# A change to a kernel

A Trainium2 kernel in raw Bass. Each change is traced through the code before it is run; then its result is given, and at the end why.

## The inputs

From the reference program:

~~~python
D_MODEL = 1024
BATCH = 1
SEQ = 1024
DEPTH = 2
HEAD_DIM = 64
POOL_WIDTH = D_MODEL // 4
POOL_WINDOWS = (2, 4, 8, 16)
N_POOL_GROUPS = len(POOL_WINDOWS)
POOL_GC = POOL_WIDTH // N_POOL_GROUPS
ATTN_WIDTH = D_MODEL - POOL_WIDTH
N_ATTN_HEADS = ATTN_WIDTH // HEAD_DIM
DIL_PATTERNS = ((128, 1), (512, 4), (2048, 16))
HEADS_PER_PATTERN = N_ATTN_HEADS // len(DIL_PATTERNS)
ROT_DIM = HEAD_DIM // 4
ROPE_THETA = 500000.0
BLK = 128
D_FF = 4 * D_MODEL
PLE_DIM = 256
EPS = 1e-6
DEPTH_2 = 1
ATT_HEAD_DIM = 64
D_ATT = D_MODEL // 2
N_ATT_HEADS = D_ATT // ATT_HEAD_DIM
D_CONV = D_MODEL // 2
N_CONV_GROUPS = 8
CONV_WIDTH = 31
Q_BLOCK = 128
LN_EPS = 1e-5
GATE_INIT_STD = 0.02
DEEPNORM_ALPHA = (2 * DEPTH_2) ** 0.25
DEEPNORM_BETA = (8 * DEPTH_2) ** -0.25
IN_WIDTHS = (D_ATT, D_ATT, D_ATT, D_ATT, D_CONV, D_CONV, D_CONV, D_MODEL, D_MODEL)
D_IN = sum(IN_WIDTHS)
_first_inputs = second_inputs
_narrow_inputs = second_inputs
_drawn_inputs = setup_inputs
def setup_inputs(seed=0):
    out = dict(first_inputs(seed))
    for name, value in second_inputs(seed + 1).items():
        if name != "x":
            out[name + "_2"] = value
    return out
def setup_inputs(seed=0):
    import zlib
    import numpy as np
    out = dict(_drawn_inputs(seed))
    spreads = {}
    factors = {'norm1': 4.762,
     'pool_scale': 5.034,
     'norm3': 200.0,
     'norm2': 8.0,
     'p': 4.289,
     'w_gate': 6.149,
     'w_ple': 4.282}
    for name, (base, spread) in spreads.items():
        noise = np.random.default_rng([zlib.crc32(name.encode()), seed]).standard_normal(out[name].shape)
        drawn = base * np.exp(spread * noise) if base else spread * noise
        out[name] = __import__('jax').numpy.asarray(drawn.astype(out[name].dtype))
    for name, factor in factors.items():
        out[name] = (out[name] * factor).astype(out[name].dtype)
    return out
~~~

## The kernel

This version passes the check below. Parts that the changes do not touch are left out, as marked.

~~~python
import math
import numpy as np
import concourse.bass as bass
from concourse import mybir
F32 = mybir.dt.float32
F32R = mybir.dt.float32r
I32 = mybir.dt.int32
ALU = mybir.AluOpType
ACT = mybir.ActivationFunctionType
P = 128
KC = 8
S = 1024
HALF = 512
ROUND = 12582912.0
TWO_PI = 2.0 * math.pi
PI_A = 6.28125
PI_B = float(np.float32(np.round((TWO_PI - PI_A) * 2 ** 20) / 2 ** 20))
PI_C = float(np.float32(TWO_PI - PI_A - PI_B))
BIG = 1.0e30
DEPTH = 2
PART_A, PART_B, FFN, GATE, PANELS = 20, 28, 36, 100, 108
BLOCKS, UP = 8, 4
# ... lines 23 to 25 left out
HALVES = 2 * FFN + 4 * KC
GATE_AT = 2 * FFN
# ... lines 28 to 30 left out
def half_no(l, n, hf, ple=0):
# ... lines 32 to 34 left out
        m = 2 * n + hf
    else:
# ... lines 37 to 42 stand in the diff
A11, A12, A22, S1, S2, S3, S4 = "A11", "A12", "A22", "S1", "S2", "S3", "S4"
B11, T2, T1, T3, B21, B22, T4 = range(7)
PRODUCTS = [(A11, B11, 0), (S2, T2, 1), (S1, T1, 2), (S3, T3, 3), (A12, B21, 0), (S4, B22, 2), (A22, T4, 3)]
U2, U4, C22, C11, C12, C21, DRAINS = range(7)
# ... lines 47 to 53 left out
def drain_no(l, b, r, k):
    return 32 * (BLOCKS * l + b) + (2 * r + up_order(r).index(k) if r < UP else 2 * UP + DRAINS * (r - UP) + k)
def ffn_use(b, r, k):
    return 24 * b + (2 * r + up_order(r).index(k) if r < UP else 2 * UP + 4 * (r - UP) + k)
def use_drained(l, use):
    b, i = divmod(use, 24)
    if i < 2 * UP:
        return 32 * (BLOCKS * l + b) + i + 1
    j, k = divmod(i - 2 * UP, 4)
    return drain_no(l, b, UP + j, (C11, U2, C12, C21)[k]) + 1
# ... lines 64 to 69 left out
def hid_no(table, l, b, x, i):
    return len(table) * (BLOCKS * l + b) + table.index((x, i))
# ... lines 72 to 79 stand in the diff
    def put(m, k, *job):
# ... lines 81 to 93 stand in the diff
        put(m0, 4, "turn_v", unit, 1)
        for s in range(STEPS + 2):
            put(m0 + 1 + s // 2, 2 + 4 * (s % 2), "step", unit, s)
    for c in range(2):
        for hf in range(2):
            put(26 + c, 0 + 4 * hf, "pool", c, hf)
    put(28, 3, "stat_in", 0)
    put(29, 4, "shares", 0)
    for hf in range(2):
# ... lines 103 to 112 left out
    for hf in range(2):
# ... lines 114 to 117 left out
        at[m].sort(key=lambda x: x[0])
    return at
WEAVE = weave()
SIDE_KINDS = ("stat", "turn_v", "pool", "turn_w", "spread", "stat2", "turn_p", "stat3")
SIDE = [job for m in sorted(WEAVE) for _, job in WEAVE[m] if job[0] in SIDE_KINDS]
ROOTS = ("stat", "stat2", "stat3")
SIDE_AT = {job: i for i, job in enumerate(SIDE)}
# ... lines 125 to 148 stand in the diff
    return Y_FIRST + l * (Y_ALL - 64) + (kind if kind == Y_HN2 else kind - 64) + at
def y_no(l, kind, i, hf):
    at = HN3_ORDER.index((i, hf)) if kind == Y_HN3 else 2 * i + hf
    return Y_FIRST + l * Y_ALL + kind + at
def y_hid(l, b, r, hf):
    return Y_FIRST + l * Y_ALL + Y_HID + 2 * UP * b + 2 * r + up_order(r).index(hf)
# ... lines 155 to 165 left out
ROUNDS = [(qb, part, min(HALF, P * (qb + 1) - HALF * part)) for qb in range(8) for part in range(1 + qb // 4)]
TURN_LAG, MEET_LAG = 2, 3
STEPS2 = len(ROUNDS) + MEET_LAG
def weave2():
    at = {}
    def put(m, k, *job):
        at.setdefault(m, []).append((k, job))
# ... lines 173 to 213 left out
def two_blocks(nc, x, p, positions, norm1, w_in, pool_w, pool_scale, w_out, norm2, w_up, w_down,
# ... lines 215 to 222 left out
    def place(name, shape, dt=F32, at=None):
        size = 4 * int(np.prod(shape[1:]))
        offset = cursor[0] if at is None else at
        if at is None:
            cursor[0] += -(-size // 32) * 32
        return nc.alloc_sbuf_tensor_at(name, shape, dt, offset=offset)
    TILE = 4 * S
    at_h = cursor[0]
    h = place("h", [P, KC, S])
    at_P = cursor[0]
    P_hi = place("P_hi", [P, KC, S], F32R)
    P_lo = place("P_lo", [P, KC, S], F32R)
    at_Q = cursor[0]
# ... lines 236 to 238 left out
    w_hi = place("w_hi", [P, 2, KC, P], F32R)
    at_w_lo = cursor[0]
    w_lo = place("w_lo", [P, 2, KC, P], F32R)
    at_rstd = cursor[0]
    rstd = place("rstd", [P, S])
    at_sumsq = cursor[0]
    sumsq = place("sumsq", [P, S])
    at_ple = cursor[0]
    ple_raw = place("ple_raw", [P, 2, P])
    ple_hi = place("ple_hi", [P, 2, P], F32R)
    ple_lo = place("ple_lo", [P, 2, P], F32R)
    at_tmp = cursor[0]
    tmp = place("tmp", [P, HALF])
    at_spare = cursor[0]
    p_raw = place("p_raw", [P, 4, 256])
    s_half = place("s_half", [P, HALF])
    ident = place("ident", [P, P])
    ones = place("ones", [P, P])
    at_mask = cursor[0]
    mask = place("mask", [P, 2, P])
    pool_bd = place("pool_bd", [P, 2, P])
# ... lines 260 to 266 stand in the diff
    taps = place("taps", [P, 4, TAPS])
    conv_par = place("conv_par", [P, 3, 4])
    proj_bias = place("proj_bias", [P, KC])
    neg_mean = place("neg_mean", [P, 8])
    deviation = place("deviation", [P, 8])
# ... lines 272 to 302 left out
    hid_hi = [place(f"hid_hi{x}", [P, 2, HALF], F32R, at=at_P + x * TILE) for x in range(7)]
    hid_lo = [place(f"hid_lo{x}", [P, 2, HALF], F32R, at=at_P + (7 + x) * TILE) for x in range(7)]
    hid_sums = [place(f"hid_sums{x}", [P, 2, HALF], at=at_P + (7 + x) * TILE) for x in range(7)]
    w_sums = place("w_sums", [P, 2, KC, P], at=at_w_lo)
    at_row1 = (at_spare, at_P + 14 * TILE)
    at_a22 = (at_P + 15 * TILE + 2048, at_P + 15 * TILE)
    row1_hi = [place(f"row1_hi{i}", [P, 4, P], F32R, at=at_row1[i]) for i in range(2)]
# ... lines 310 to 320 stand in the diff
    at_rope = at_ple
    pair_at = [[at_P, at_P + TILE, at_P + 2 * TILE], [at_P + 3 * TILE, at_P + 8 * TILE, at_P + 9 * TILE]]
# ... lines 323 to 325 left out
    att2 = place("att2", [P, 4, S], at=at_P + 4 * TILE)
# ... lines 327 to 352 left out
    ring = [nc.alloc_psum_tensor(f"ring{i}", [P, S], F32) for i in range(2)]
    aux = [nc.alloc_psum_tensor(f"aux{i}", [P, S], F32) for i in range(2)]
    bank = [(ring + aux)[b // 2][:, HALF * (b % 2):HALF * (b % 2) + HALF] for b in range(8)]
    side, scores, turned, attend_bank = bank[3], bank[4:6], bank[6], bank[7]
    squares = bank[4:6]
    score_bank, turn_banks, meet_bank = aux[0][:].rearrange("p (e n) -> p e n", e=2), (bank[6], bank[3]), bank[7]
    x_banks = bank[6:8]
    y_banks = bank[4:8] + bank[0:4]
    ffn_banks = bank[6:8] + bank[0:3]
    h_d = nc.dram_tensor("h_scratch", (DEPTH, KC, P, S), F32, kind="Internal").ap()
    stats_d = nc.dram_tensor("stats_scratch", (DEPTH, 2, S, GROUPS, 4), F32, kind="Internal").ap()
    rope_d = nc.dram_tensor("rope_scratch", (4, 8, S), F32, kind="Internal").ap()
    sem = nc.alloc_semaphore
    x_loaded = [[sem(f"x_loaded{hf}{i}") for i in range(4)] for hf in range(2)]
    table_loaded = sem("table_loaded")
# ... lines 368 to 374 left out
    tables_stored = sem("tables_stored")
    rope_loaded = sem("rope_loaded")
    rows_swapped = sem("rows_swapped")
    spilled = [sem(f"spilled{k}") for k in range(KC)]
# ... lines 379 to 384 left out
    eps_made = sem("eps_made")
# ... lines 386 to 390 left out
    mix_done = sem("mix_done")
    rope_set = sem("rope_set")
# ... lines 393 to 399 stand in the diff
    drained = sem("drained")
# ... lines 401 to 409 left out
    side_done = sem("side_done")
# ... lines 411 to 422 stand in the diff
    probs_taken = sem("probs_taken")
# ... lines 424 to 427 left out
    table_step = sem("table_step")
    half_free = sem("half_free")
    summed = sem("summed")
    rstd_ready = sem("rstd_ready")
    source_ready = sem("source_ready")
# ... lines 433 to 512 left out
    def half_cols(hf):
        return slice(hf * HALF, hf * HALF + HALF)
# ... lines 515 to 627 left out
        for hf in range(2):
# ... lines 629 to 702 left out
        for hf in range(2):
# ... lines 704 to 707 left out
    def _(pool):
# ... lines 709 to 739 left out
        def split_pair(n):
# ... lines 741 to 759 left out
            g.tensor_tensor(w_lo[:, slot], w_sums[:, slot], w_hi[:, slot].bitcast(F32), ALU.subtract).then_inc(w_ready, 1)
        def split_ple(l, f):
            at = l * KC + f
            pool.wait_ge(ple_raw_loaded, 16 * (at + 1))
            if f:
                pool.wait_ge(half_done, half_no(l, GATE + f - 1, 1, 1) + 1)
            else:
                pool.wait_ge(drained, drain_no(l, BLOCKS - 1, 2 * UP - 1, U2) + 1)
# ... lines 768 to 773 stand in the diff
            pool.wait_ge(mix_step, mix_count)
        def window(dst, src, w, part=slice(0, P)):
            g.tensor_tensor(dst[part, 0:w], src[part, 0:w], ones[part, 0:w], ALU.mult).then_inc(mix_step, 1)
            mixed()
            g.tensor_tensor(dst[part, w:S], src[part, w:S], src[part, 0:S - w], ALU.add).then_inc(mix_step, 1)
# ... lines 779 to 781 left out
        def mixing(l, i):
# ... lines 783 to 794 left out
            elif i == 2:
                g.tensor_tensor(pool_u[:, 0], a, pool_u[:, 0], ALU.subtract).then_inc(mix_done, 1)
# ... lines 797 to 802 left out
            else:
                g.tensor_tensor(pool_u[:, 1], a, pool_u[:, 1], ALU.subtract).then_inc(mix_done, 1)
# ... lines 805 to 810 stand in the diff
        def attention_consts(l):
            if l:
                pool.wait_ge(side_done, side_no(l - 1, "turn_p", 1, 1) + 1)
# ... lines 814 to 823 left out
            g.tensor_tensor(sel[:], sel_made[:], one.broadcast_to([P, GROUPS, P]), ALU.mult).then_inc(sel_step, 1)
# ... lines 825 to 831 left out
        g.affine_select(out=mask[:, 0], in_=mask[:, 0], compare_op=ALU.is_ge, fill=-BIG, base=0, pattern=[[1, P]], channel_multiplier=-1).then_inc(const_step, 1)
# ... lines 833 to 846 stand in the diff
                g.memset(small[64 * e:64 * e + 64, 1 + c:2 + c], 1.0 / w).then_inc(const_step, 1)
                for t in range(16):
                    g.memset(first16[64 * e:64 * e + 64, c, t:t + 1], 1.0 / min(t + 1, w)).then_inc(const_step, 1)
                const_settled(17)
# ... lines 851 to 856 stand in the diff
                    split(l * PANELS + n)
                if n == 1:
                    prepare(l)
                if n == 2:
# ... lines 861 to 866 stand in the diff
            nonlocal hi_made
            slot, at = n % 2, (chunks_of(n) + 1) // 2
            ks = slice(0, at) if part == 0 else slice(at, chunks_of(n))
            width = ks.stop - ks.start
            if part == 0:
                pool.wait_ge(raw_loaded[slot], raw_count(n))
                pool.wait_ge(half_done, half2_no(n - 2 - ALL, 1) + 1)
            g.tensor_tensor(w_hi[:, slot, ks], w_raw[:, slot, ks], one.broadcast_to([P, width, P]), ALU.mult).then_inc(w_hi_ready, 1)
# ... lines 875 to 951 left out
    def _(pe):
        t = nc.tensor
        def triple(o, wh, wl, xh, xl, first, last):
            t.matmul(o, wh, xh, start=first, stop=False)
            t.matmul(o, wh, xl, start=False, stop=False)
            return t.matmul(o, wl, xh, start=False, stop=last)
        def operand(l, n, k, hf):
# ... lines 959 to 961 left out
            elif n < PART_B:
# ... lines 963 to 965 left out
                else:
                    i = (c - 2) // 2
                    hi, lo, at = shared_hi[0][:, i, cols], shared_lo[0][:, i, cols], source_no(l, SHARED0, i, hf)
                first = n == PART_A
            elif n < FFN:
                hi, lo, at, first = shared_hi[1][:, k, cols], shared_lo[1][:, k, cols], source_no(l, SHARED1, k, hf), n == PART_B
            elif n < GATE:
                hi, lo, at, first = Q_hi[:, k, cols], Q_lo[:, k, cols], source_no(l, HN2, k, hf), n == FFN
            else:
                hi, lo, at, first = Q_hi[:, k, cols], Q_lo[:, k, cols], source_no(l, HN3, k, hf), n == GATE
# ... lines 976 to 978 left out
        def side_starts(l, *job):
# ... lines 980 to 984 left out
            if kind in ROOTS:
                pe.wait_ge(rooted, stat_no(l, ROOTS.index(kind), *args) + 1)
            elif kind == "turn_v":
                pe.wait_ge(v_taken, v_no(l, *args) + 1)
            elif kind == "pool":
                pe.wait_ge(source_ready, source_no(l, POOLED, *args) + 1)
            elif kind == "turn_w":
                pe.wait_ge(rows_lo_ready, 2 * (2 * l + args[0]) + args[1] + 1)
# ... lines 993 to 1003 stand in the diff
            pe.wait_ge(half_free, half_no(l, 4 + 3 * unit, 1) + 1)
            for j in range(4):
                mm = t.transpose(side[:, j * P:j * P + P], v_feat[:, (4 * b + j) * P:(4 * b + j) * P + P], ident[:])
            mm.then_inc(side_done, 1)
        def attention_step(l, unit, s):
            g, buf = unit % GROUPS, unit % 2
            if s >= 2:
# ... lines 1011 to 1015 left out
                for e in range(2):
                    rows = slice(64 * e, 64 * e + 64)
                    for b, jj in enumerate(blocks):
                        mm = t.matmul(attend_bank[rows, 0:P], v_t[buf][:, jj, rows],
                                      probs_t[:, e, b * P:b * P + P], start=(b == 0), stop=(b == len(blocks) - 1))
                mm.then_inc(attended, 1)
            if 1 <= s <= STEPS:
# ... lines 1023 to 1026 left out
                for e in range(2):
                    for b in range(2 if has_prev(g, j) else 1):
                        mm = t.transpose(turned[:, 256 * e + b * P:256 * e + b * P + P], probs[:, j % 2, e, b * P:b * P + P], ident[:])
# ... lines 1030 to 1049 left out
        def turn_w(l, c, hf):
            side_starts(l, "turn_w", c, hf)
            pe.wait_ge(share_step, 8 * (2 * l + c) + 8)
            for j in range(4):
                mm = t.transpose(side[0:6, j * P:j * P + P], weights[:, 4 * hf + j].rearrange("p g e -> p (g e)"), ident[:])
# ... lines 1055 to 1062 left out
        def turn_p(l, c, hf):
            side_starts(l, "turn_p", c, hf)
            pe.wait_ge(p_loaded, 16 * (2 * l + hf + 1))
            for b in range(4):
                mm = t.transpose(side[:, b * P:b * P + P], p_raw[:, b, c * P:c * P + P], ident[:])
            mm.then_inc(side_done, 1)
        def woven(l, m, k):
            for at, job in WEAVE.get(m, ()):
                if at != k:
# ... lines 1072 to 1080 stand in the diff
                    sum_features(l, args[0], max(sum_no(l, Y_HN3, i, args[0]) for i in range(KC)) + 1, *job)
                elif kind == "turn_v":
# ... lines 1083 to 1091 left out
                elif kind == "turn_p":
                    turn_p(l, *args)
        def turn_x(i):
# ... lines 1095 to 1121 stand in the diff
                if l == 0 and n == 1 and hf == 0:
                    turn_x(KC + k)
        def use_starts(l, use):
            if use >= 5:
                pe.wait_ge(drained, use_drained(l, use - 5))
# ... lines 1127 to 1132 left out
        def half_up(l, b, r, hf):
            n = FFN + 2 * UP * b + r
            g, begins = l * PANELS + n, hf == up_order(r)[0]
            slot, to = g % 2, use_starts(l, ffn_use(b, r, hf))
            for k in range(KC):
                if begins and k in (0, KC // 2):
                    pe.wait_ge(w_ready, 2 * g + 1 + k // (KC // 2))
                hi, lo = operand(l, n, k, hf)
                mm = triple(to, w_hi[:, slot, k], w_lo[:, slot, k], hi, lo, k == 0, k == KC - 1)
# ... lines 1142 to 1145 left out
        def pair_down(l, b, j):
            r = UP + j
            g = l * PANELS + FFN + 2 * UP * b + r
            slot, nth, buf = g % 2, pair_no(g), pair_no(g) % 2
# ... lines 1150 to 1153 left out
            for k, (w, x, at) in enumerate(PRODUCTS):
# ... lines 1155 to 1165 left out
                for i in range(2):
# ... lines 1167 to 1170 left out
                    t.matmul(to[at], wh, xl, start=False, stop=False, skip_group_check=True)
                    mm = t.matmul(to[at], wl, xh, start=False, stop=(i == 1), skip_group_check=True)
# ... lines 1173 to 1186 stand in the diff
            turn_x(i)
        pe.wait_ge(eps_made, 1)
        for l in range(DEPTH):
# ... lines 1190 to 1238 left out
        def score(c, r):
# ... lines 1240 to 1245 left out
            for e in range(2):
                rows = slice(64 * e, 64 * e + 64)
                mm = t.matmul(score_bank[:, e, 0:n], q2[buf][rows, qb * P:qb * P + P], k2[buf][rows, first:first + n], start=True, stop=True)
            mm.then_inc(z_scored, 1)
        def woven2(m2, k):
            for at, job in WEAVE2.get(m2, ()):
# ... lines 1252 to 1258 left out
                else:
                    c, u = args
                    if meets_after(u) is not None:
                        meet(c, meets_after(u))
                    if TURN_LAG <= u < len(ROUNDS) + TURN_LAG:
                        turn_weights(c, u - TURN_LAG)
                    if u < len(ROUNDS):
# ... lines 1266 to 1272 stand in the diff
            for k in range(KC):
                if hf == 0 and k in (0, KC // 2):
                    pe.wait_ge(w_ready, 2 * (ALL + m) + 1 + k // (KC // 2))
                if m == 0:
                    pe.wait_ge(source_ready, source_no(DEPTH - 1, HN1, k, hf) + 1)
                src_hi, src_lo = (P_hi, P_lo) if m < QKV else (Q_hi, Q_lo)
                mm = triple(bank[no % 3], w_hi[:, slot, k], w_lo[:, slot, k], src_hi[:, k, cols], src_lo[:, k, cols], k == 0, k == KC - 1)
                if k == KC - 1:
                    mm.then_inc(half_done, 1)
# ... lines 1282 to 1287 left out
        def panel2(m, src_hi, src_lo, ready, kc=KC):
            slot, nth = m % 2, m - G_ATT
# ... lines 1290 to 1348 left out
        for nh in range(2):
            for k in range(4):
                for b in range(8):
# ... lines 1352 to 1355 left out
                    mm = add_rows(b, k)
                if k % 2:
                    mm.then_inc(rows_passed, 1)
            for b in range(8):
                for k in range(4, KC):
                    if b == 0:
                        rows_ready(nh, k)
                    mm = add_rows(b, k, k == KC - 1)
                mm.then_inc(y_summed, 1)
    @block.scalar
# ... lines 1366 to 1374 stand in the diff
                return
            l, at = divmod(before - Y_FIRST, Y_ALL)
            if before < Y_FIRST:
                act.wait_ge(summed, before + 1)
            elif Y_HID <= at < Y_HN3:
                b, i = divmod(at - Y_HID, 2 * UP)
# ... lines 1381 to 1389 left out
        def square(k, hf, y):
            square_starts(y)
            a.activation(squares[y % 2], h[:, k, half_cols(hf)], ACT.Square).then_inc(squared, 1)
        def upper(dst, gain, k, hf):
            cols = half_cols(hf)
            a.activation(dst[:, k, cols], h[:, k, cols], ACT.Copy, scale=gain[:, k:k + 1]).then_inc(hi_ready, 1)
        def root(l, hf, *job):
            cols = half_cols(hf)
            act.wait_ge(side_done, side_no(l, *job) + 1)
            if job[0] == "stat" and l:
# ... lines 1400 to 1426 stand in the diff
                act.wait_ge(spilled[4 + 3 * unit], 16 * (l + 1))
            a.activation(v_t[unit % 2][:, 4 * b:4 * b + 4].rearrange("p j c -> p (j c)"), side, ACT.Copy).then_inc(v_taken, 1)
        def attention_step(l, unit, s):
            c, g = divmod(unit, GROUPS)
# ... lines 1431 to 1465 left out
        def share_exp(l, c):
            act.wait_ge(share_step, 8 * (2 * l + c) + 3)
            a.activation(share[:], share[:], ACT.Exp, scale=SCALE).then_inc(shares_exped, 1)
        def take_rows(l, c, hf):
            act.wait_ge(side_done, side_no(l, "turn_w", c, hf) + 1)
            a.activation(rows_hi[0:6, :], side[0:6, :], ACT.Copy).then_inc(rows_hi_ready, 1)
        def take_shared(l, c, hf, g):
            act.wait_ge(shared, 6 * (2 * l + c) + 3 * hf + g + 1)
# ... lines 1474 to 1485 stand in the diff
                    attention_step(l, *args)
# ... lines 1487 to 1598 left out
        for hf in range(2):
# ... lines 1600 to 1701 left out
    def _(dve):
        v = nc.vector
        at_table = 0
        def table_settled():
# ... lines 1706 to 1730 stand in the diff
            if k == 0 if first is None else first:
                v.tensor_copy(sumsq[:, cols], squares[y % 2]).then_inc(summed, 1)
            else:
                dve.wait_ge(summed, no)
                v.tensor_tensor(sumsq[:, cols], squares[y % 2], sumsq[:, cols], ALU.add).then_inc(summed, 1)
        def lower(hi, lo, gain, k, hf, no):
            cols = half_cols(hf)
            dve.wait_ge(hi_ready, no + 1)
# ... lines 1739 to 1757 stand in the diff
            v.reciprocal(rstd[:, cols], rstd[:, cols]).then_inc(rstd_ready, 1)
        def scale_rope(l, hf):
# ... lines 1760 to 1763 left out
            v.tensor_tensor(rope_c[:, cols], rope_c[:, cols], rstd[:, cols], ALU.mult).then_inc(roped, 1)
            v.tensor_tensor(rope_s[:, cols], rope_s[:, cols], rstd[:, cols], ALU.mult).then_inc(roped, 1)
# ... lines 1766 to 1841 left out
        def lower_rows(l, c, hf):
            at = 2 * (2 * l + c) + hf
            dve.wait_ge(rows_hi_ready, at + 1)
            v.tensor_tensor(rows_lo[0:6, :], side[0:6, :], rows_hi[0:6, :].bitcast(F32), ALU.subtract).then_inc(rows_lo_ready, 1)
        def weigh(l, c, hf, g):
            cols, at = half_cols(hf), 6 * (2 * l + c) + 3 * hf + g
            no = source_no(l, SHARED1 if c else SHARED0, g, hf)
# ... lines 1849 to 1851 left out
            v.tensor_tensor(attn[c][:, g, cols], side, attn[c][:, g, cols], ALU.mult).then_inc(shared, 1)
# ... lines 1853 to 1862 stand in the diff
                if kind == "stat":
# ... lines 1864 to 1866 left out
                elif kind == "stat3":
# ... lines 1868 to 1877 left out
                elif kind == "turn_w":
# ... lines 1879 to 1886 stand in the diff
            y, i, square_bank, other = y_hid(l, b, r, hf), r % 2, squares[y_hid(l, b, r, hf) % 2], squares[1 - y_hid(l, b, r, hf) % 2]
# ... lines 1888 to 1891 left out
            def lower_of(x, source):
                dve.wait_ge(hid_high, hid_no(HID_HIGHS, l, b, x, i) + 1)
                v.tensor_tensor(hid_lo[x][:, i], source, hid_hi[x][:, i].bitcast(F32), ALU.subtract).then_inc(hid_ready, 1)
# ... lines 1895 to 1977 left out
        def add_to(l, n, hf, dst, old):
            no = half_no(l, n, hf)
            dve.wait_ge(half_done, no + 1)
            v.tensor_tensor(dst, bank[no % 3], old, ALU.add).then_inc(half_free, 1)
        for l in range(DEPTH):
            for hf in range(2):
# ... lines 1984 to 1989 stand in the diff
                unit, i = divmod(n - 2, 3)
# ... lines 1991 to 2025 left out
            for f in range(KC):
                for hf in range(2):
                    no, cols, at = half_no(l, GATE + f, hf), half_cols(hf), 2 * KC * l + 2 * f + hf
                    woven(l, no - l * HALVES)
                    dve.wait_ge(rstd_ready, stat_no(l, 2, hf) + 1)
# ... lines 2031 to 2040 stand in the diff
                    for k in (f,) if f < 6 else (6, 7) if f == 7 else ():
                        lower(P_hi, P_lo, norm1_gain(l + 1), k, hf, source_no(l, HN1, k, hf))
        def low_part2(lo, hi, src, source):
            dve.wait_ge(hi2_ready, source + 1)
            v.tensor_tensor(lo, src, hi.bitcast(F32), ALU.subtract).then_inc(source2_ready, 1)
# ... lines 2046 to 2070 left out
        for hf in range(2):
# ... lines 2072 to 2161 left out
        def ln_settled(wait=True):
# ... lines 2163 to 2269 left out
    arrays, args = {}, []
# ... lines 2271 to 2275 left out
    args.append(nc.dram_tensor("rates", (P, 1), F32, kind="ExternalInput").ap())
# ... lines 2277 to 2280 left out
~~~

## The check

Each version is built for the chip and then run in the instruction-level simulator with its race detector on. The run must end, and the outputs must be finite and agree with the reference within bounds. A version can fail by a data race, a semaphore race, a deadlock, NaN or inf, wrong values, a read of memory that it has not written, or a refusal by the build. The simulator fills memory that was never written with NaN and refuses most reads of bytes that still belong to an earlier tile. The race detector takes semaphore waits and drains, with what follows from them, as order. Queue order serves between TensorE's matmuls and transposes, except in the row-tile case below; on another engine it does not order a compute instruction's write after an earlier compute instruction's read, whatever the distance. It also counts as data races, when nothing orders them, two engines on one PSUM bank and 32-partition quadrant, reads included; two matmuls from different row tiles of one tiling mode into one bank and quadrant; and two Pool instructions in which different Q7 cores both read or both write the same 16 partitions, the cores being counted from each operand's start partition. A wait on an engine's compute instruction covers its earlier compute instructions. Most reads of SBUF or PSUM bytes last written under another tensor's name are refused, padding included.

## Change 1, to the kernel above

~~~diff
--- before.py
+++ after.py
@@ -37,6 +37,16 @@
         assert n >= GATE
         m = GATE_AT + 4 * (n - GATE) + 2 * hf + ple
     return l * HALVES + m
+def half_bank_no(no):
+    l, m = divmod(no, HALVES)
+    if l < DEPTH and m >= GATE_AT:
+        return (6, 7, 0, 1, 2)[(24 * BLOCKS + m - GATE_AT) % 5]
+    return no % 3
+def half_before(no):
+    l, m = divmod(no, HALVES)
+    if l < DEPTH and GATE_AT <= m < GATE_AT + 5:
+        return None
+    return max((n for n in range(max(no - 8, 0), no) if half_bank_no(n) == half_bank_no(no)), default=None)
 def panel_end(g):
     l, n = divmod(g, PANELS)
     return half_no(l, n, 1) + 1
@@ -72,8 +82,7 @@
 HN3_ORDER = [(0, 0), (1, 0), (2, 0), (3, 0), (0, 1), (4, 0), (5, 0), (6, 0), (7, 0)] + [(k, 1) for k in range(1, 8)]
 HN3_WITHIN = {0: [], 1: HN3_ORDER[0:2], 2: HN3_ORDER[2:5], 3: HN3_ORDER[5:8]}
 HN3_AFTER = HN3_ORDER[8:9]
-HN3_BETWEEN = {("turn_p", 0, 0): HN3_ORDER[9:10], ("turn_p", 1, 0): HN3_ORDER[10:13], ("stat3", 0): HN3_ORDER[13:16]}
-ENDED = HN3_ORDER[:9] + [(0, -1)] + HN3_ORDER[9:10] + [(1, -1)] + HN3_ORDER[10:]
+HN3_BETWEEN = {("turn_p", 0, 0): HN3_ORDER[9:10], ("turn_p", 1, 0): HN3_ORDER[10:16]}
 STEPS = 8
 def weave():
     at = {}
@@ -81,13 +90,13 @@
         at.setdefault(m, []).append((k, job))
     def put_a(u, *job):
         put(2 * PART_A + u // len(CHUNKS_A), u % len(CHUNKS_A), *job)
-    put(1, 1, "stat", 0)
-    put(3, 1, "stat", 1)
+    put(1, 3, "stat", 0)
+    put(3, 4, "stat", 1)
     for hf in range(2):
         put(UP_AT[hf], 7, "stat2", hf)
         put(GATE_AT + 2 * hf, 7, "stat3", hf)
         for c in range(2):
-            put(GATE_AT + 2 * hf, (1, 5, 3, 5)[2 * hf + c], "turn_p", c, hf)
+            put(GATE_AT + 2 * hf, (0, 3, 1, 4)[2 * hf + c], "turn_p", c, hf)
     for unit in range(UNITS - 1):
         m0 = 2 * (2 + 3 * (unit + 1))
         put(m0, 1, "turn_v", unit, 0)
@@ -125,24 +134,21 @@
 def side_no(l, *job):
     return l * len(SIDE) + SIDE_AT[job]
 HN1_FIRST = 16
-POOLED, SHARED0, SHARED1, HN2, HN3, PLE, HN1, SOURCES = 0, 4, 10, 16, 32, 48, 52, 68
+POOLED, SHARED0, SHARED1, HN2, HN3, HN1, SOURCES = 0, 4, 10, 16, 32, 48, 64
 def source_no(l, kind, i, hf):
     base = HN1_FIRST + l * SOURCES + kind
     if kind in (POOLED, HN2):
         return base + 2 * i + hf
     if kind == HN3:
-        return base + ENDED.index((i, hf))
-    if kind == PLE and hf == 0:
-        return base - PLE + HN3 + ENDED.index((i, -1))
+        return base + HN3_ORDER.index((i, hf))
     if kind in (SHARED0, SHARED1):
         return base + 3 * hf + i
-    if kind == PLE:
-        return base + i + 3 * hf
-    turn = 2 * i + hf if i < 6 else 12 + 2 * hf + i - 6
-    return base + (turn - 2 if turn == 0 else turn)
+    return base + (2 * i + hf if i < 6 else 12 + 2 * hf + i - 6)
+def p_no(l, c, hf):
+    return 4 * l + 2 * hf + c
 def hn1_no(l, k, hf):
     return 8 * hf + k if l == 0 else source_no(l - 1, HN1, k, hf)
-Y_FIRST = 8
+Y_FIRST = 16
 Y_HN2, Y_HID, Y_HN3, Y_HN1, Y_ALL = 0, 16, 80, 96, 112
 def sum_no(l, kind, i, hf):
     at = HN3_ORDER.index((i, hf)) if kind == Y_HN3 else 2 * i + hf
@@ -260,7 +266,6 @@
     gains = place("gains", [P, DEPTH, 3, KC])
     pool_gain = place("pool_gain", [P, DEPTH, 2])
     final_gain = place("final_gain", [P, KC])
-    rate = place("rate", [P, 1])
     small = place("small", [P, 8])
     first16 = place("first16", [P, 2, 16])
     bias2 = place("bias2", [P, 44])
@@ -310,11 +315,12 @@
     row1_lo = [place(f"row1_lo{i}", [P, 4, P], F32R, at=at_row1[i] + 2048) for i in range(2)]
     a22_hi = [place(f"a22_hi{i}", [P, 2, P], F32R, at=at_a22[i]) for i in range(2)]
     a22_lo = [place(f"a22_lo{i}", [P, 2, P], F32R, at=at_a22[i] + 1024) for i in range(2)]
+    p_turned = place("p_turned", [P, 2, HALF], at=at_P + 12 * TILE)
     p1_copy = place("p1_copy", [P, HALF], at=at_ple + 1024)
     x_raw = place("x_raw", [P, 8, D], at=at_Q + 4 * TILE)
-    x_square = place("x_square", [P, 4, HALF], at=at_Q + 2 * TILE)
-    pos_int = place("pos_int", [P, 64], I32, at=at_Q + 15 * TILE)
-    pos = place("pos", [P, 64], at=at_Q + 15 * TILE + 256)
+    pos_int = place("pos_int", [P, 8], I32, at=at_Q + 15 * TILE)
+    pos = place("pos", [P, 8], at=at_Q + 15 * TILE + 64)
+    rate = place("rate", [P, 8], at=at_Q + 15 * TILE + 128)
     ang = place("ang", [P, 64], at=at_Q + 15 * TILE + 512)
     turns = place("turns", [P, 64], at=at_Q + 15 * TILE + 768)
     tables = place("tables", [P, 3, 64], at=at_Q + 15 * TILE + 1024)
@@ -393,7 +399,6 @@
     swap_cleared = sem("swap_cleared")
     attn_consts = sem("attn_consts")
     sel_step = sem("sel_step")
-    x_summed = sem("x_summed")
     x_turned = sem("x_turned")
     half_done = sem("half_done")
     prod_done = sem("prod_done")
@@ -411,12 +416,15 @@
     scored = sem("scored")
     probs_turned = sem("probs_turned")
     attended = sem("attended")
+    table_warm = sem("table_warm")
     x_taken_act = sem("x_taken_act")
     x_taken_dve = sem("x_taken_dve")
-    x_squared = sem("x_squared")
     sin_done = sem("sin_done")
     squared = sem("squared")
     hi_ready = sem("hi_ready")
+    p_copied = sem("p_copied")
+    p_hi_ready = sem("p_hi_ready")
+    p_ready = sem("p_ready")
     rooted = sem("rooted")
     v_taken = sem("v_taken")
     exped = sem("exped")
@@ -768,6 +776,10 @@
             g.tensor_tensor(ple_hi[:], ple_raw[:], one.broadcast_to([P, 2, P]), ALU.mult).then_inc(ple_hi_ready, 1)
             pool.wait_ge(ple_hi_ready, at + 1)
             g.tensor_tensor(ple_lo[:], ple_raw[:], ple_hi[:].bitcast(F32), ALU.subtract).then_inc(ple_ready, 1)
+        def lower_p(l, c, hf):
+            at = (slice(None), 6 + c, half_cols(hf))
+            pool.wait_ge(p_hi_ready, p_no(l, c, hf) + 1)
+            g.tensor_tensor(P_lo[at], p_turned[:, c], P_hi[at].bitcast(F32), ALU.subtract).then_inc(p_ready, 1)
         def mixed():
             nonlocal mix_count
             mix_count += 1
@@ -805,6 +817,8 @@
         def prepare(l):
             for k in range(2):
                 pool.wait_ge(spilled[k], 16 * (l + 1))
+            if l == 0:
+                pool.wait_ge(squared, KC + 2)
             g.memset(rope_s[:], 0.0).then_inc(rope_set, 1)
             g.memset(rope_c[:], 1.0).then_inc(rope_set, 1)
             g.memset(swapped_rows[:], 0.0).then_inc(swap_cleared, 1)
@@ -833,14 +847,6 @@
         g.affine_select(out=mask[:, 1], in_=mask[:, 1], compare_op=ALU.is_ge, fill=-BIG, base=0, pattern=[[-1, P]], channel_multiplier=1).then_inc(const_step, 1)
         const_settled(2)
         split(1)
-        for k in range(KC):
-            pool.wait_ge(x_squared, k + 1)
-            if k == 0:
-                g.tensor_copy(sumsq[:, HALF:S], x_square[:, 0]).then_inc(x_summed, 1)
-            else:
-                pool.wait_ge(x_summed, k)
-                g.tensor_tensor(sumsq[:, HALF:S], sumsq[:, HALF:S], x_square[:, k % 4], ALU.add).then_inc(x_summed, 1)
-        pool.wait_ge(x_summed, KC)
         for c in range(2):
             for e in range(2):
                 w = (2, 4, 8, 16)[2 * c + e]
@@ -851,6 +857,9 @@
         g.memset(neg_mean[:], 0.0).then_inc(consts_made, 1)
         for l in range(DEPTH):
             for n in range(PANELS):
+                if n == GATE + 1:
+                    for c in range(2):
+                        lower_p(l, c, 0)
                 if is_pair(l * PANELS + n):
                     split_pair(l * PANELS + n)
                 elif l or n >= 2:
@@ -861,6 +870,9 @@
                     attention_consts(l)
                 if 4 <= n < 10:
                     mixing(l, n - 4)
+                if n == GATE + 1:
+                    for c in range(2):
+                        lower_p(l, c, 1)
                 if n >= GATE:
                     split_ple(l, n - GATE)
         def split_part(n, part):
@@ -993,11 +1005,10 @@
             elif kind == "spread":
                 pe.wait_ge(shared, 6 * (2 * l + args[0]) + 3 * args[1] + args[2] + 1)
             else:
-                pe.wait_ge(source_ready, source_no(l, PLE, *args) + 1)
+                pe.wait_ge(p_copied, p_no(l, *args) + 1)
         def sum_features(l, hf, squares_summed, *job):
             side_starts(l, *job)
-            if squares_summed is not None:
-                pe.wait_ge(summed, squares_summed)
+            pe.wait_ge(summed, squares_summed)
             t.matmul(side, ones[:], sumsq[:, half_cols(hf)], start=True, stop=True).then_inc(side_done, 1)
         def turn_v(l, unit, b):
             side_starts(l, "turn_v", unit, b)
@@ -1072,9 +1083,7 @@
                     continue
                 kind, args = job[0], job[1:]
                 if kind == "stat":
-                    if l == 0 and args[0] == 1:
-                        pe.wait_ge(x_summed, KC)
-                    sum_features(l, args[0], sum_no(l - 1, Y_HN1, 7, args[0]) + 1 if l else Y_FIRST if args[0] == 0 else None, *job)
+                    sum_features(l, args[0], sum_no(l - 1, Y_HN1, 7, args[0]) + 1 if l else KC * (args[0] + 1), *job)
                 elif kind == "stat2":
                     sum_features(l, args[0], sum_no(l, Y_HN2, 7, args[0]) + 1, *job)
                 elif kind == "stat3":
@@ -1095,27 +1104,27 @@
             hf, k = divmod(i, KC)
             pe.wait_ge(x_loaded[hf][k // 2], 16)
             if i >= 2:
-                if i - 2 < KC:
-                    pe.wait_ge(x_taken_act, i - 1)
-                else:
-                    pe.wait_ge(x_taken_dve, i - 1 - KC)
+                pe.wait_ge(x_taken_dve if i % 2 else x_taken_act, i // 2)
             for b in range(4):
                 mm = t.transpose(x_banks[i % 2][:, b * P:b * P + P], x_raw[:, 4 * hf + b, k * P:k * P + P], ident[:])
             mm.then_inc(x_turned, 1)
+        def half_starts(no):
+            l, m = divmod(no, HALVES)
+            if half_before(no) is not None:
+                pe.wait_ge(half_free, half_before(no) + 1)
+            elif l < DEPTH and m >= GATE_AT:
+                pe.wait_ge(drained, use_drained(l, 24 * BLOCKS + m - GATE_AT - 5))
         def half(l, n, hf):
             no, g = half_no(l, n, hf), l * PANELS + n
             slot, kc = g % 2, chunks_of(g)
-            if no >= 3:
-                pe.wait_ge(half_free, no - 2)
-            if n == GATE and hf == 0:
-                pe.wait_ge(drained, drain_no(l, BLOCKS - 1, 2 * UP - 1, C11) + 1)
+            half_starts(no)
             for k in range(kc):
                 if hf == 0 and k == 0:
                     pe.wait_ge(w_ready, 2 * g + 1)
                 if hf == 0 and k == (kc + 1) // 2:
                     pe.wait_ge(w_ready, 2 * g + 2)
                 hi, lo = operand(l, n, k, hf)
-                mm = triple(bank[no % 3], w_hi[:, slot, k], w_lo[:, slot, k], hi, lo, k == 0, k == kc - 1)
+                mm = triple(bank[half_bank_no(no)], w_hi[:, slot, k], w_lo[:, slot, k], hi, lo, k == 0, k == kc - 1)
                 if k == kc - 1:
                     mm.then_inc(half_done, 1)
                 woven(l, no - l * HALVES, k)
@@ -1173,14 +1182,14 @@
                 mm.then_inc(prod_done, 1)
         def half_ple(l, f, hf):
             no = half_no(l, GATE + f, hf, 1)
-            pe.wait_ge(half_free, no - 2)
+            half_starts(no)
             if hf == 0:
                 pe.wait_ge(ple_ready, l * KC + f + 1)
             cols = half_cols(hf)
             for c in range(2):
                 if f == 0:
-                    pe.wait_ge(source_ready, source_no(l, PLE, c, hf) + 1)
-                mm = triple(bank[no % 3], ple_hi[:, c], ple_lo[:, c], P_hi[:, 6 + c, cols], P_lo[:, 6 + c, cols], c == 0, c == 1)
+                    pe.wait_ge(p_ready, p_no(l, c, hf) + 1)
+                mm = triple(bank[half_bank_no(no)], ple_hi[:, c], ple_lo[:, c], P_hi[:, 6 + c, cols], P_lo[:, 6 + c, cols], c == 0, c == 1)
             mm.then_inc(half_done, 1)
         pe.wait_ge(consts_made, 1)
         for i in range(KC):
@@ -1266,7 +1275,7 @@
                         score(c, u)
         def half2(m, hf):
             no, slot = half2_no(m, hf), m % 2
-            pe.wait_ge(half_free, no - 2)
+            half_starts(no)
             cols = half_cols(hf)
             if m == QKV:
                 pe.wait_ge(xn_ready, 16 if hf else 12)
@@ -1366,9 +1375,10 @@
     def _(act):
         a = nc.scalar
         act.dma_start(gains[:, 0, 0], norm1[0].rearrange("(k q) -> q k", q=P)).then_inc(gain0_loaded, 16)
-        for f in range(8):
-            act.dma_start(pos_int[16 * f:16 * f + 16], positions.rearrange("o (t c) -> (o t) c", c=64)).then_inc(table_loaded, 16)
-            act.dma_start(rate[16 * f:16 * f + 16], rates[8 + f:9 + f].partition_broadcast(16).rearrange("p a b -> p (a b)")).then_inc(table_loaded, 16)
+        act.dma_start(pos_int[:], positions.rearrange("o (t c) -> (o t) c", c=8)).then_inc(table_loaded, 16)
+        act.dma_start(rate[:], rates[8:16].partition_broadcast(P).rearrange("p a b -> p (a b)")).then_inc(table_loaded, 16)
+        act.wait_ge(eps_made, 1)
+        a.activation(deviation[:, 0:1], ones[:, 0:1], ACT.Copy).then_inc(table_warm, 1)
         def square_starts(y):
             before = y - 2
             if before < 0:
@@ -1400,27 +1410,38 @@
                 act.wait_ge(half_free, half_no(l - 1, PANELS - 1, hf) + 1)
             a.activation(rstd[:, cols], side, ACT.Sqrt, scale=1.0 / D, bias=small[:, 0:1]).then_inc(rooted, 1)
         act.wait_ge(gain0_loaded, 16)
+        def copy_x(i):
+            hf, k = divmod(i, KC)
+            act.wait_ge(x_turned, i + 1)
+            a.activation(h[:, k, half_cols(hf)], x_banks[0], ACT.Copy).then_inc(x_taken_act, 1)
+        def upper_x(i):
+            hf, k = divmod(i, KC)
+            act.wait_ge(x_taken_dve if i % 2 else x_taken_act, i // 2 + 1)
+            upper(P_hi, gains[:, 0, 0], k, hf)
+        for hf in range(2):
+            copy_x(KC * hf)
+            upper_x(KC * hf)
+            for k in (2, 4, 6):
+                copy_x(KC * hf + k)
+                upper_x(KC * hf + k - 1)
+                upper_x(KC * hf + k)
+            upper_x(KC * hf + 7)
+            if hf == 0:
+                for k in range(KC):
+                    square(k, 0, k)
+        root(0, 0, "stat", 0)
         for k in range(KC):
-            act.wait_ge(x_turned, k + 1)
-            a.activation(h[:, k, 0:HALF], x_banks[k % 2], ACT.Copy).then_inc(x_taken_act, 1)
-            act.wait_ge(x_taken_act, k + 1)
-            square(k, 0, k)
-            upper(P_hi, gains[:, 0, 0], k, 0)
+            square(k, 1, KC + k)
+            act.dma_start(h_d[0, k], h[:, k]).then_inc(spilled[k], 16)
         act.wait_ge(table_step, 8)
         a.activation(tables[:, 0], ang[:], ACT.Sin).then_inc(sin_done, 1)
         act.wait_ge(table_step, 10)
         a.activation(tables[:, 2], turns[:], ACT.Sin).then_inc(sin_done, 1)
-        for k in range(KC):
-            act.wait_ge(x_taken_dve, k + 1)
-            if k >= 4:
-                act.wait_ge(x_summed, k - 3)
-            a.activation(x_square[:, k % 4], h[:, k, HALF:S], ACT.Square).then_inc(x_squared, 1)
-            upper(P_hi, gains[:, 0, 0], k, 1)
-            act.dma_start(h_d[0, k], h[:, k]).then_inc(spilled[k], 16)
-        act.wait_ge(table_step, 11)
-        act.wait_ge(sin_done, 2)
+        act.wait_ge(sin_done, 1)
+        a.activation(tables[:, 1], tables[:, 0], ACT.Copy, scale=-1.0).then_inc(sin_done, 1)
+        act.wait_ge(sin_done, 3)
         for i, table in enumerate((0, 1, 2, 2)):
-            act.dma_start(rope_d[i].rearrange("f (t c) -> (f t) c", c=64), tables[:, table]).then_inc(tables_stored, 16)
+            act.dma_start(rope_d[i].rearrange("f (t c) -> t f c", c=8), tables[:, table].rearrange("t (f c) -> t f c", c=8)).then_inc(tables_stored, 16)
         def take_v(l, unit, b):
             act.wait_ge(side_done, side_no(l, "turn_v", unit, b) + 1)
             if unit < 2 and b == 0:
@@ -1474,12 +1495,17 @@
             a.activation(shared_hi[c][:, g, half_cols(hf)], attn[c][:, g, half_cols(hf)], ACT.Copy).then_inc(hi_ready, 1)
         def take_p(l, c, hf):
             act.wait_ge(side_done, side_no(l, "turn_p", c, hf) + 1)
-            a.activation(P_hi[:, 6 + c, half_cols(hf)], side, ACT.Copy).then_inc(hi_ready, 1)
+            if hf:
+                act.wait_ge(p_ready, p_no(l, c, 0) + 1)
+            a.activation(p_turned[:, c], side, ACT.Copy).then_inc(p_copied, 1)
+            act.wait_ge(p_copied, p_no(l, c, hf) + 1)
+            a.activation(P_hi[:, 6 + c, half_cols(hf)], p_turned[:, c], ACT.Copy).then_inc(p_hi_ready, 1)
         def woven(l, m):
             for _, job in WEAVE.get(m, ()):
                 kind, args = job[0], job[1:]
                 if kind in ("stat", "stat2", "stat3"):
-                    root(l, args[0], *job)
+                    if l or job != ("stat", 0):
+                        root(l, args[0], *job)
                 elif kind == "turn_v":
                     take_v(l, *args)
                 elif kind == "step":
@@ -1706,25 +1732,27 @@
             nonlocal at_table
             at_table += 1
             dve.wait_ge(table_step, at_table)
-        limit = float(np.nextafter(np.float32(math.pi), np.float32(0)))
-        dve.wait_ge(table_loaded, 16 * 16)
-        v.tensor_copy(pos[:], pos_int[:]).then_inc(table_step, 1)
-        table_settled()
-        v.tensor_scalar(ang[:], pos[:], rate[:, 0:1], None, ALU.mult).then_inc(table_step, 1)
-        table_settled()
-        v.tensor_scalar(turns[:], ang[:], 1.0 / TWO_PI, ROUND, ALU.mult, ALU.add).then_inc(table_step, 1)
-        table_settled()
-        v.tensor_scalar(turns[:], turns[:], -ROUND, None, ALU.add).then_inc(table_step, 1)
-        table_settled()
-        for part in (PI_A, PI_B, PI_C):
-            v.scalar_tensor_tensor(ang[:], turns[:], -part, ang[:], ALU.mult, ALU.add).then_inc(table_step, 1)
+        def angles():
+            limit = float(np.nextafter(np.float32(math.pi), np.float32(0)))
+            dve.wait_ge(table_loaded, 16 * 2)
+            v.tensor_copy(pos[:], pos_int[:]).then_inc(table_step, 1)
             table_settled()
-        v.tensor_scalar(ang[:], ang[:], limit, -limit, ALU.min, ALU.max).then_inc(table_step, 1)
-        table_settled()
-        v.scalar_tensor_tensor(turns[:], ang[:], -1.0, ang[:], ALU.mult, ALU.max).then_inc(table_step, 1)
-        table_settled()
-        v.tensor_scalar(turns[:], turns[:], -1.0, math.pi / 2, ALU.mult, ALU.add).then_inc(table_step, 1)
-        table_settled()
+            v.tensor_tensor(ang[:].rearrange("p (f c) -> p f c", c=8), pos[:].rearrange("p (a c) -> p a c", a=1).broadcast_to([P, 8, 8]),
+                            rate[:].rearrange("p (f a) -> p f a", a=1).broadcast_to([P, 8, 8]), ALU.mult).then_inc(table_step, 1)
+            table_settled()
+            v.tensor_scalar(turns[:], ang[:], 1.0 / TWO_PI, ROUND, ALU.mult, ALU.add).then_inc(table_step, 1)
+            table_settled()
+            v.tensor_scalar(turns[:], turns[:], -ROUND, None, ALU.add).then_inc(table_step, 1)
+            table_settled()
+            for part in (PI_A, PI_B, PI_C):
+                v.scalar_tensor_tensor(ang[:], turns[:], -part, ang[:], ALU.mult, ALU.add).then_inc(table_step, 1)
+                table_settled()
+            v.tensor_scalar(ang[:], ang[:], limit, -limit, ALU.min, ALU.max).then_inc(table_step, 1)
+            table_settled()
+            v.scalar_tensor_tensor(turns[:], ang[:], -1.0, ang[:], ALU.mult, ALU.max).then_inc(table_step, 1)
+            table_settled()
+            v.tensor_scalar(turns[:], turns[:], -1.0, math.pi / 2, ALU.mult, ALU.add).then_inc(table_step, 1)
+            table_settled()
         def add_square(k, hf, y, no, first=None):
             cols = half_cols(hf)
             dve.wait_ge(squared, y + 1)
@@ -1739,19 +1767,19 @@
             v.scalar_tensor_tensor(lo[:, k, cols], h[:, k, cols], gain[:, k:k + 1], hi[:, k, cols].bitcast(F32), ALU.mult, ALU.subtract)\
                 .then_inc(source_ready, 1)
         dve.wait_ge(gain0_loaded, 16)
-        for k in range(KC):
-            add_square(k, 0, k, k)
-            lower(P_hi, P_lo, gains[:, 0, 0], k, 0, k)
-        dve.wait_ge(sin_done, 1)
-        v.tensor_scalar(tables[:, 1], tables[:, 0], -1.0, None, ALU.mult).then_inc(table_step, 1)
-        for k in range(KC):
-            dve.wait_ge(x_turned, KC + k + 1)
-            v.tensor_copy(h[:, k, HALF:S], x_banks[k % 2]).then_inc(x_taken_dve, 1)
-            if k >= 1:
-                dve.wait_ge(x_taken_dve, k)
-                lower(P_hi, P_lo, gains[:, 0, 0], k - 1, 1, KC + k - 1)
-        dve.wait_ge(x_taken_dve, KC)
-        lower(P_hi, P_lo, gains[:, 0, 0], 7, 1, 2 * KC - 1)
+        for hf in range(2):
+            for k in range(KC):
+                if k % 2:
+                    i = KC * hf + k
+                    dve.wait_ge(x_turned, i + 1)
+                    v.tensor_copy(h[:, k, half_cols(hf)], x_banks[1]).then_inc(x_taken_dve, 1)
+                for at in (k - 2, k - 1) if k % 2 else ():
+                    if at >= 0:
+                        lower(P_hi, P_lo, gains[:, 0, 0], at, hf, KC * hf + at)
+            lower(P_hi, P_lo, gains[:, 0, 0], KC - 1, hf, KC * hf + KC - 1)
+            if hf == 0:
+                for k in range(KC):
+                    add_square(k, 0, k, k)
         def invert(l, i, hf):
             cols = half_cols(hf)
             dve.wait_ge(rooted, stat_no(l, i, hf) + 1)
@@ -1853,10 +1881,6 @@
             dve.wait_ge(hi_ready, no + 1)
             v.tensor_tensor(shared_lo[c][:, g, cols], attn[c][:, g, cols], shared_hi[c][:, g, cols].bitcast(F32), ALU.subtract)\
                 .then_inc(source_ready, 1)
-        def lower_p(l, c, hf):
-            cols, no = half_cols(hf), source_no(l, PLE, c, hf)
-            dve.wait_ge(hi_ready, no + 1)
-            v.tensor_tensor(P_lo[:, 6 + c, cols], side, P_hi[:, 6 + c, cols].bitcast(F32), ALU.subtract).then_inc(source_ready, 1)
         def woven(l, m):
             for _, job in WEAVE.get(m, ()):
                 kind, args = job[0], job[1:]
@@ -1879,8 +1903,6 @@
                     lower_rows(l, *args)
                 elif kind == "spread":
                     weigh(l, *args)
-                elif kind == "turn_p":
-                    lower_p(l, *args)
                 if job in HN3_BETWEEN:
                     lower_h(l, HN3_BETWEEN[job])
         def take_hidden(l, b, r, s, hf):
@@ -1984,6 +2006,10 @@
                 woven(l, 2 * hf + 1)
                 for n in range(2):
                     take_pool_input(l, n, hf)
+                if l == 0 and hf == 0:
+                    for k in range(KC):
+                        add_square(k, 1, KC + k, KC + k)
+                    angles()
             for hf in range(2):
                 scale_rope(l, hf)
             for n in range(2, PART_A):
@@ -2031,10 +2057,10 @@
                     dve.wait_ge(half_done, no + 1)
                     if at:
                         dve.wait_ge(gated, at)
-                    v.tensor_tensor(tmp[:], bank[no % 3], rstd[:, cols], ALU.mult).then_inc(half_free, 1)
+                    v.tensor_tensor(tmp[:], bank[half_bank_no(no)], rstd[:, cols], ALU.mult).then_inc(half_free, 1)
                     dve.wait_ge(sigmoided, at + 1)
                     dve.wait_ge(half_done, half_no(l, GATE + f, hf, 1) + 1)
-                    v.tensor_tensor(tmp[:], bank[(no + 1) % 3], tmp[:], ALU.mult).then_inc(half_free, 1)
+                    v.tensor_tensor(tmp[:], bank[half_bank_no(no + 1)], tmp[:], ALU.mult).then_inc(half_free, 1)
                     dve.wait_ge(half_free, half_no(l, GATE + f, hf, 1) + 1)
                     v.tensor_tensor(h[:, f, cols], h[:, f, cols], tmp[:], ALU.add).then_inc(gated, 1)
                     add_square(f, hf, y_no(l, Y_HN1, f, hf), sum_no(l, Y_HN1, f, hf))
~~~

### Trace

1. Hunks in order.
- `half_bank_no`/`half_before`: gate halves rotate over banks 6,7,0,1,2.
- `HN3_BETWEEN`, `ENDED`, `weave` slots.
- PLE leaves `source_no`; `SOURCES`=64, `p_no` added, `Y_FIRST`=16.
- `rate`, `pos`, `pos_int` reshaped; `p_turned` at `at_P + 12 * TILE`; `x_square` removed.
- Semaphores: `x_summed`, `x_squared` out; `table_warm`, `p_copied`, `p_hi_ready`, `p_ready` in.
- Pool: `lower_p` added, x sum removed, `prepare` waits `squared`.
- PE: `side_starts`, stat waits, `turn_x`, `half_starts`, `half_ple`.
- ACT: table DMAs, warm copy, x copies, squares, sines, `take_p`.
- DVE: `angles`, x copies, sums; `lower_p` and `turn_p` removed; gate banks.

2. Gate banks. `HALVES`=72+32=104, `GATE_AT`=72. The index is (192+m-72)%5 = m%5, so m=72 takes bank 0, 73 bank 1, 74 bank 2, 75 bank 6, 76 bank 7, 77 bank 0. For m=72..76, `use_drained(l, 24 * BLOCKS + m - GATE_AT - 5)` names uses 187..191. Use 187 is index 2 of `ffn_banks`, bank 0; use 191 is index 1, bank 7. For m=77 the search covers 69..76 and takes the maximum, 72, also bank 0.

3. Does leaving the gate ring collide? No 104 uses bank 104%3=2; the last eight gate halves m=96..103 hold 7,0,1,2,6,7,0,1, so it waits for m=99. No 105 (bank 0) finds 102, and 106 (bank 1) finds 103. At 208 (bank 1) it finds 207, 209 finds bank 2 at 203, and 210 finds bank 0 at 206. From 211 on, no-3 is the match. Both DVE gate reads use `half_bank_no`. Squares stay on 4 and 5, side on 3. Banks 6 and 7 next serve attention (bank 6 the transposes, bank 7 the matmuls), several half waits later.

4. Start-up transposes. `turn_x(i)` waits `x_taken_dve if i % 2 else x_taken_act, i // 2`: i=2 needs ACT 1, i=3 DVE 1, i=8 ACT 4, i=15 DVE 7. ACT copies even i from `x_banks[0]`, DVE odd from `x_banks[1]`, so counts match. Uppers run 0,1,2,...,7 per half and lowers 0 | 1,2 | 3,4 | 5,6 | 7, matching `no`. ACT reads even h after `x_taken_act` i//2+1 and odd h after `x_taken_dve`, which also covers its later squares and spills.

5. Can the new order deadlock? PE at m=1, k=3 wants `summed` 8. ACT squares half 0 and DVE adds it before either needs a second-half transpose beyond those issued; DVE's first such wait is `x_turned` 10, given at k=1. PE then runs transposes 11 to 15. ACT's `root(0, 0, "stat", 0)` follows its x loop; the woven copy is skipped for l=0. DVE then inverts, takes the pool input of half 0 (m=0,1), adds squares 8..15 and runs `angles`. ACT square y=10 needs `summed` 9, which DVE supplies. PE m=3 waits `half_free` 1, already given, and at k=4 `summed` 16. No loop closes.

6. Square numbering. y=16 gives before=14 < 16, so `summed` 15; y=17 asks 16. The first adds number 16, equal to `Y_FIRST`, and later numbers are based on it.

7. `prepare` overwrites bytes apparently shared with h[0], h[1]. Spilled DMAs are issued behind squares that may still read h, and `squared` >= 10 covers y=8,9. What of DVE's lowers of k=0,1, half 1? ACT's `upper_x(15)` waits `x_taken_dve` 8, the copy of k=7, and that DVE copy follows both lowers; a wait covers earlier instructions. ACT then issues the DMA and Pool waits for it.

8. Tables. 1024 positions as [128,8]; `rates[8:16]` broadcast as [128,8]. Byte ranges 0–32, 64–96, 128–160, 512, 768, 1024–1792 are disjoint. `table_step` reaches 2 after the product, 7 after three parts, 8 clamp, 9, 10, matching ACT's 8 and 10. Two DMAs give 32. ACT's negated table waits `sin_done` 1 and the stores 3. `rope_d[i]` viewed t f c with c=8 receives f,c blocks: element f, 8t+c, as computed. All operands are SBUF and legal. Which later tensors share `at_Q + 15 * TILE` lies in left-out lines.

9. Warm copy: `ones` is read after `eps_made`, the wait PE also relies on before its sums with `ones`. Its creation line is left out.

10. p path. `p_turned` is 4096 bytes, exactly one TILE: hid_lo5/hid_sums5 before and P_lo[:,4] after. ACT writes it after `side_done` of a transpose behind every FFN matmul; the Trainium skill's TensorE page says matmuls complete in program order, so PE's reads are over. ACT copies, waits `p_copied`, writes P_hi; Pool waits `p_hi_ready`; PE waits `p_ready`. Half 1 overwrites p_turned[c] only after `p_ready` of `p_no(l, c, 0)`. DVE's P_lo[:,4] write at f=4 follows `half_done` of matmuls behind f=0's four `p_ready` waits. Counts 4l+2hf+c match the woven order (0,0),(1,0),(0,1),(1,1).

11. Pool order at the gate: split(GATE), split_ple 0, lower_p half 0, split(GATE+1), lower_p half 1, split_ple 1. m=72 needs only split(GATE), m=73 ple 0 and `p_ready` 2, m=75 `p_ready` 4. split_ple 1 waits m=75, issued after lower_p half 1 on Pool. That closes forward.

12. Sources: 4+6+6+16+16+16=64. HN1 order is 2i+hf to 11, then 12,13 (half 0) and 14,15 (half 1), the DVE loop's order at f=7. HN3 indices 9 and 10..15 follow the two first-half `turn_p` jobs, before half m=74 reads them; stat3 of half 0 needs only index 8. ACT's HN3 upper order is in left-out lines.

13. Weighing: no fault was found on printed lines. The riskiest access is `p_turned` over recycled hidden/P_lo bytes, closed by `pe.wait_ge(p_ready, p_no(l, c, hf) + 1)` and ACT's `p_ready` wait. The Q-region tail for the delayed tables is the residual risk. The forecast is a pass.

Verdict before the run: it passes the check (chance of passing: 77 in 100).

### Result

The version passed the check. It also gave the right result on a Trainium2 chip.

## Why change 1 passed

A near version failed with a data race:

~~~text
RaceCondition: Single-core race (core 0)
WRITE(rope_s_81) without proper synchronization with prior op READ(h_49) which is Activation instruction #40, but this WRITE is only synchronized with Activation instructions through #33.
Prior Instruction I-21327 : ACT Activation wait:S[summed]>=8 out=[dt.float32@aux0_set+512:[[1024, 128], [1, 512]]] in=[dt.float32@h_49_set+1536:[[8192, 128], [1, 512]], 0, 1, 0] func=ActivationFunctionType.Square  update:S[squared]++1
Current Instruction I-1282 :  PL Memset wait:S[spilled1]>=16 out=[dt.float32@rope_s_81_set:[[1024, 128], [1, 1024]]] mode=Const constant=0  update:S[rope_set]++1
~~~

From that version to this one:

~~~diff
--- before.py
+++ after.py
@@ -818,4 +818,6 @@
             for k in range(2):
                 pool.wait_ge(spilled[k], 16 * (l + 1))
+            if l == 0:
+                pool.wait_ge(squared, KC + 2)
             g.memset(rope_s[:], 0.0).then_inc(rope_set, 1)
             g.memset(rope_c[:], 1.0).then_inc(rope_set, 1)
~~~

The easiest place to break is `prepare(0)`, where Pool clears `rope_s` over bytes of `h`. Before the change, Pool itself ran `pool.wait_ge(x_squared, k + 1)` for all eight second-half squares, so those reads of `h` had ended before the memsets. The change removes that loop; the squares stay on ACT, now as `square(k, 1, KC + k)`, each followed by the spill DMA.

The wait on `spilled[1]` shows that the DMA has landed. It does not show that the square issued just ahead of the DMA on ACT has finished reading. The Trainium skill's PSUM page says a sequencer waits only for the dispatch of earlier instructions, and off TensorE the check does not let queue order put a compute instruction's write after an earlier compute instruction's read.

The near version's message names this pair: I-21327, a Square reading `h_49` from element 1536, which is k=1, second half (1024+512), against memset I-1282 on `rope_s_81`, whose printed wait is on `spilled1`. The Square's `S[summed]>=8` fits y=9.

`pool.wait_ge(squared, KC + 2)` asks for 10, which is squares y=0 to 9. That covers both k=0 and k=1 of the second half, and by the check's rule ACT's earlier uppers too.

The trace in hindsight. The forecast was right. Step 7 decided it: it saw that the spills are "issued behind squares that may still read h" and closed that with `squared` >= 10, the wait that the near version lacked. Step 13 ranked `p_turned` as the riskiest access, while the near run broke at `prepare`. The overlap of `rope_s` with `h`, only "apparently shared" in step 7, rested on left-out placements; the message confirms it. Steps 8, 9 and 12 left the Q-region tail, the creation of `ones` and the HN3 upper order to left-out lines; the pass settles them for the check, and the right chip result speaks for that run alone.

To carry over. When a change removes a loop of waits from one engine, list every later overwrite that relied on them; a wait on a DMA's semaphore does not cover an engine read issued just ahead of that DMA on the same queue, unless that engine waited for the read to finish, or drained, before issuing the DMA.
